# A change to a kernel

A Trainium2 kernel in raw Bass. Each change is traced through the code before it is run; then its result is given, and at the end why.

## The inputs

From the reference program:

~~~python
D_MODEL = 2048
BATCH = 1
SEQ = 256
DEPTH = 2
N_MIXERS = 2
N_POOL_LAYERS = (DEPTH + 1) // 2
N_DSA_LAYERS = DEPTH // 2
POOL_WINDOWS = (2, 4, 8, 16)
N_POOL_GROUPS = 4
POOL_GROUP = D_MODEL // N_POOL_GROUPS
HEAD_DIM = 128
N_HEADS = D_MODEL // HEAD_DIM
N_KV_HEADS = 4
KV_GROUP = N_HEADS // N_KV_HEADS
IDX_HEADS = 16
IDX_DIM = 128
INDEX_TOPK = 256
Q_BLOCK = 128
ROPE_THETA = 500000.0
ROT_DIM = HEAD_DIM // 4
Q_COLS = N_HEADS * HEAD_DIM
K_COLS = N_KV_HEADS * HEAD_DIM
V_COLS = N_KV_HEADS * HEAD_DIM
IQ_COLS = IDX_HEADS * IDX_DIM
IK_COLS = IDX_DIM
IW_COLS = IDX_HEADS
DSA_IN = Q_COLS + K_COLS + V_COLS + IQ_COLS + IK_COLS + IW_COLS
N_MEM = 256
XATTN_HEADS = 4
XATTN_DIM = 128
XATTN_WIDTH = XATTN_HEADS * XATTN_DIM
D_FF = ((8 * D_MODEL + 3 * 256 - 1) // (3 * 256)) * 256
NORM_EPS = 1e-6
kernel_name = "hybrid_pool_dsa_memxattn_block"
_drawn_inputs = setup_inputs
def setup_inputs(seed: int = 0) -> dict:
    key = jax.random.key(seed)
    ks = jax.random.split(key, 16)
    f32 = jnp.float32
    D = D_MODEL
    x = jax.random.normal(ks[0], (BATCH, SEQ, D), f32)
    mem = jax.random.normal(ks[1], (BATCH, N_MEM, D), f32)
    offset = jax.random.randint(ks[2], (BATCH, 1), 0, 4096, dtype=jnp.int32)
    positions = (offset + jnp.arange(SEQ, dtype=jnp.int32)[None, :]).astype(jnp.int32)
    norm_gains = 1.0 + 0.02 * jax.random.normal(ks[3], (DEPTH, 6, D), f32)
    mem_norm = 1.0 + 0.02 * jax.random.normal(ks[4], (D,), f32)
    pool_w = jax.random.normal(ks[5], (N_POOL_LAYERS, N_POOL_GROUPS, POOL_GROUP, POOL_GROUP), f32) * POOL_GROUP ** -0.5
    pool_scale = 1.0 + 0.02 * jax.random.normal(ks[6], (N_POOL_LAYERS, D), f32)
    dsa_w_in = jax.random.normal(ks[7], (N_DSA_LAYERS, D, DSA_IN), f32) * D ** -0.5
    dsa_w_out = jax.random.normal(ks[8], (N_DSA_LAYERS, Q_COLS, D), f32) * Q_COLS ** -0.5
    xattn_wq = jax.random.normal(ks[9], (DEPTH, D, XATTN_WIDTH), f32) * D ** -0.5
    xattn_wkv = jax.random.normal(ks[10], (DEPTH, D, 2 * XATTN_WIDTH), f32) * D ** -0.5
    xattn_wo = jax.random.normal(ks[11], (DEPTH, XATTN_WIDTH, D), f32) * XATTN_WIDTH ** -0.5
    ffn_w_gate_up = jax.random.normal(ks[12], (DEPTH, D, 2 * D_FF), f32) * D ** -0.5
    ffn_w_down = jax.random.normal(ks[13], (DEPTH, D_FF, D), f32) * D_FF ** -0.5
    return {"x": x, "mem": mem, "positions": positions, "norm_gains": norm_gains,
            "mem_norm": mem_norm, "pool_w": pool_w, "pool_scale": pool_scale,
            "dsa_w_in": dsa_w_in, "dsa_w_out": dsa_w_out, "xattn_wq": xattn_wq,
            "xattn_wkv": xattn_wkv, "xattn_wo": xattn_wo,
            "ffn_w_gate_up": ffn_w_gate_up, "ffn_w_down": ffn_w_down}
def setup_inputs(seed=0):
    import zlib
    import numpy as np
    out = dict(_drawn_inputs(seed))
    spreads = {}
    factors = {}
    for name, (base, spread) in spreads.items():
        noise = np.random.default_rng([zlib.crc32(name.encode()), seed]).standard_normal(out[name].shape)
        drawn = base * np.exp(spread * noise) if base else spread * noise
        out[name] = __import__('jax').numpy.asarray(drawn.astype(out[name].dtype))
    for name, factor in factors.items():
        out[name] = (out[name] * factor).astype(out[name].dtype)
    return out
~~~

## The kernel

This version passes the check below. Parts that the changes do not touch are left out, as marked.

~~~python
import numpy as np
import concourse.bass as bass
from concourse import mybir
from contextlib import ExitStack
F32 = mybir.dt.float32
F32R = mybir.dt.float32r
I32 = mybir.dt.int32
ALU = mybir.AluOpType
ACT = mybir.ActivationFunctionType
AX_X = mybir.AxisListType.X
P = 128
T = 256
HALVES = T // P
D = 2048
C = D // P
D_FF = 5632
CF = D_FF // P
LAYERS = 2
POOL_WINDOWS = (2, 4, 8, 16)
REACH = P + max(POOL_WINDOWS)
HEADS, KV_HEADS, IDX_HEADS, X_HEADS = 16, 4, 16, 4
ROT = P // 4
TOPK = T // 4
# ... lines 24 to 26 left out
NEG = -1e30
TAKEN = -3e38
TAKEN_BELOW = -2e38
# ... lines 30 to 36 stand in the diff
DOWN = CF // 2
GLU_GROUPS = D_FF // (2 * P)
OUT_GROUPS = C // BANKS
IDX_UNITS = C // 4
UNITS = (4 * FULL + OUT_GROUPS * PAIR + LAYERS * (FULL + OUT_GROUPS * PAIR + GLU_GROUPS * FULL + OUT_GROUPS * DOWN)
# ... lines 42 to 44 left out
KEYS = P + T
# ... lines 46 to 48 left out
TWO_PI_A = 6.28125
TWO_PI_B = float(np.float32(np.round((2 * np.pi - TWO_PI_A) * 2**21) / 2**21))
TWO_PI_C = float(np.float32(2 * np.pi - TWO_PI_A - TWO_PI_B))
ROUND = 1.5 * 2.0**23
PI_BELOW = 3.1415925
class Plan:
    def __init__(self):
        self.place, self.start, self.end, self.units, self.norm = {}, {}, {}, 0, {}
        self.in_set, self.last, self.pending, self.sum_before = [0, 0], 1, {}, {}
        self.set_before = {}
        self.filled = {}
        self.weights = []
# ... lines 61 to 71 left out
        self.group(("mem_keys", 1), FULL)
        self.cross(0)
# ... lines 74 to 92 stand in the diff
        self.sum_squares("before_cross1")
# ... lines 94 to 103 stand in the diff
        self._put(name)
        self.start[name] = self.units
# ... lines 106 to 113 stand in the diff
        self.set_before[name] = self.in_set[1 - self.last]
        self.pending[1 - self.last] = name
# ... lines 116 to 120 left out
    def ffn(self, l):
        self.group(("glu", l, 0), FULL)
        self.sum_squares(f"before_ffn{l}")
        for g in range(1, GLU_GROUPS):
            self.group(("glu", l, g), FULL)
# ... lines 126 to 133 stand in the diff
Y_ADDED = OUT_GROUPS
Y_SQUARED = OUT_GROUPS - 1 + BANKS
# ... lines 136 to 139 left out
class Seen:
    def __init__(self, eng):
        self.eng, self.count = eng, {}
    def next(self, sem, k=1):
        self.count[sem.name] = self.count.get(sem.name, 0) + k
        self.eng.wait_ge(sem, self.count[sem.name])
def hybrid_trunk(nc, xT, x_tokens, memT, positions, averages, vectors, constants, weights, outT, kv_store):
    plan = Plan()
    place_of, start, end, norm = plan.place, plan.start, plan.end, plan.norm
    ctx = ExitStack()
    with ctx:
        at = [(nc.sbuf_base + 31) // 32 * 32]
        def place(name, shape, dt, offset=None):
# ... lines 153 to 157 left out
        def sem(name):
            return ctx.enter_context(nc.semaphore(name))
        K = 1024
# ... lines 161 to 163 left out
        raw = place("raw", [P, RING, UNIT], F32)
# ... lines 165 to 175 left out
        x_square = place("x_square", [P, HALVES, D], F32, x_at)
        std = place("std", [P, T + HALVES], F32)
        rstd_post = place("rstd_post", [P, T], F32)
        rstd_pre = place("rstd_pre", [P, T + HALVES], F32)
        rstd_mem = place("rstd_mem", [P, T + HALVES], F32)
        hsum = place("hsum", [P, T], F32)
        cos = place("cos", [ROT, T], F32)
        sin = place("sin", [ROT, T], F32)
        iw = place("iw", [P, HALVES, IDX_HEADS], F32)
        x_rstd = place("x_rstd", [P, 3, HALVES], F32)
# ... lines 186 to 191 left out
        top8 = place("top8", [P, HALVES, 8], F32)
# ... lines 193 to 197 left out
        y_ffn = place("y_ffn", [P, C, T], F32, x_at + 16 * K)
# ... lines 199 to 201 left out
        average = place("average", [P, len(POOL_WINDOWS), REACH + P], F32, base + 40 * K)
        mem = place("mem", [P, C, T], F32, base + 48 * K)
        x_tok = place("x_tok", [P, HALVES, D], F32, base + 64 * K)
        ang = place("ang", [ROT, T], F32, base + 32 * K)
        turns_ = place("turns", [ROT, T], F32, base + 33 * K)
        red = place("red", [ROT, 2, T], F32, base + 34 * K)
        pos_i = place("pos_i", [ROT, T], I32, base + 36 * K)
        pos_f = place("pos_f", [ROT, T], F32, base + 37 * K)
# ... lines 210 to 212 left out
        quad = [place(f"quad{n}", [P, BANKS, T], F32, base + 4 * K * n) for n in range(2)]
        keys = place("keys", [P, KV_HEADS, T], F32, base + 8 * K)
        values = place("values", [P, HALVES, KV_HEADS * P], F32, base + 12 * K)
        ik = place("ik", [P, T], F32, base + 16 * K)
        score = place("score", [P, KEYS], F32, base + 17 * K)
        work = place("work", [P, KEYS], F32, base + 18 * K + 512)
        mask = place("mask", [P, KEYS], F32, base + 20 * K)
        swap = place("swap", [ROT, BANKS, T], F32, base + 21 * K + 512)
        masked = place("masked", [P, BANKS, KEYS], F32, base + 26 * K)
        attended = place("attended", [P, HEADS, 2 * T], F32R, base + 32 * K)
        probs = place("probs", [P, BANKS, KEYS], F32, base + 64 * K)
        probsT = place("probsT", [P, BANKS, KEYS], F32, base + 70 * K)
        ps = ctx.enter_context(nc.psum_tensor("ps", [P, 2 * BANKS, 2 * T], F32))
        def const(name):
            return consts[:, CONST_AT[name]:CONST_AT[name] + CONST[name]]
        def bank_set(n):
            return ps[:, BANKS * n:BANKS * n + BANKS, :]
        def banks(name):
# ... lines 231 to 237 stand in the diff
        landed = [sem(f"landed{n}") for n in range(RING)]
        hi_ready = sem("hi_ready")
# ... lines 240 to 250 left out
        x_squared = sem("x_squared")
# ... lines 252 to 259 left out
        q_ready = sem("q_ready")
        relu_ready = sem("relu_ready")
        npeak_ready = sem("npeak_ready")
        scores_added = sem("scores_added")
        exp_ready = sem("exp_ready")
        probs_ready = sem("probs_ready")
# ... lines 266 to 269 left out
        rstd_ready = sem("rstd_ready")
# ... lines 271 to 278 left out
        ang_ready = sem("ang_ready")
        rope_ready = sem("rope_ready")
# ... lines 281 to 287 stand in the diff
        kv_stored = sem("kv_stored")
        kv_loaded = sem("kv_loaded")
        out_done = sem("out_done")
        block = ctx.enter_context(nc.Block())
        def filled(eng, name):
            if name in end:
                eng.wait_ge(units_used, end[name])
            else:
                eng.wait_ge(psum_filled, plan.filled[name])
        def read_out(eng, name):
            which, n = place_of[name]
            eng.wait_ge(set_read[which], n + 1)
        def read_signal(name):
# ... lines 301 to 308 stand in the diff
                    sp.dma_start(raw[:, n, :], weights[bass.ds(i * RING + (RING + n), 1)].squeeze(0)).then_inc(landed[n], 16)
            for n in range(4):
                sp.wait_ge(h_ready, C * (len(MIXED) - 1) + 4 * n + 4)
                sp.dma_start(outT[:, 4 * n:4 * n + 4, :], h[:, 4 * n:4 * n + 4, :]).then_inc(out_done, 16)
            sp.wait_ge(out_done, 16 * 4)
        @block.gpsimd
        def _(pool):
# ... lines 316 to 336 left out
        def _(act):
# ... lines 338 to 347 left out
            def split_until(n):
                while split[0] < min(n, UNITS):
                    split_hi(split[0] // RING * RING, split[0] % RING)
                    split[0] += 1
            def load_table(func):
                n = warmed[0]
                warmed[0] += 1
                nc.scalar.activation(warm[0:1, n:n + 1], ones[0:1, 0:1], func)
# ... lines 356 to 358 left out
            def low_out(name, n=BANKS):
                filled(act, name)
                low_free()
                last_low[0] = name
                nc.scalar.activation(low[:, 0:n, :], banks(name)[:, 0:n, T:2 * T], ACT.Copy).then_inc(low_ready, 1)
            def root(name):
                which, n = norm[name]
                act.wait_ge(ss_ready, n + 1)
                if n:
                    act.wait_ge(rstd_ready, n)
                cols = slice(0 if name in ROW_SUMS else T, T + HALVES if name in TOKEN_SUMS else T)
                nc.scalar.activation(std[:, cols], bank_set(which)[:, BANKS - 1, cols], ACT.Sqrt,
                                     scale=1.0 / D, bias=const("eps")).then_inc(std_ready, 1)
            def output_group(y, name, group, g, gain=None):
# ... lines 373 to 396 left out
                for b in range(BANKS):
# ... lines 398 to 404 left out
                    if b == 1:
                        act.wait_ge(y_added, m * Y_ADDED + OUT_GROUPS - 1)
                    for done in ([], [0], [1, 2], [3])[b]:
# ... lines 408 to 411 left out
                        nc.scalar.activation(sq[:, done, :], y[:, BANKS * g + done, :], ACT.Square).then_inc(y_squared, 1)
            def square_h(src, name, c):
# ... lines 414 to 420 stand in the diff
                                         scale=vec[:, gain, c:c + 1]).then_inc(x_hi_ready, 1)
                    square_h(h[:, c, :], name, c)
# ... lines 423 to 449 stand in the diff
                filled(act, ("means", n))
                for c in range(8 * n, 8 * n + 8):
                    nc.scalar.activation(X[:, c, 0:T], means_at(c), ACT.Copy, scale=vec[:, 0, c:c + 1]).then_inc(x_hi_ready, 1)
# ... lines 453 to 463 stand in the diff
                    ins = nc.scalar.activation((kv, kv1)[l][:, 1, 2 * th:2 * th + 2, :],
                                               banks(("mem_values", l))[:, th, :].rearrange("p (a t) -> p a t", a=2),
# ... lines 466 to 479 stand in the diff
                load_table(ACT.Exp)
                low_out(("cross_q", l))
                name = ("cross", l)
                def head_T_out(hd):
                    act.wait_ge(head_filled, l * len(CROSS) + CROSS.index(("T", hd)) + 1)
                    nc.scalar.activation(xpT[:, hd, :, :], banks(name)[:, hd, :].rearrange("p (m t) -> p m t", m=2),
                                         ACT.Copy).then_inc(head_T, 1)
# ... lines 487 to 489 left out
                for hd in range(X_HEADS):
                    seen.next(npeak_ready)
                    for th in range(HALVES):
                        i = HALVES * hd + th
                        ins = nc.scalar.activation(xp[:, hd, th, :], banks(name)[:, hd, th * T:(th + 1) * T], ACT.Exp,
                                                   scale=cross_scale[:, 0, th:th + 1], bias=npeak[:, i:i + 1],
                                                   accum_out=total[:, i:i + 1])
# ... lines 497 to 505 left out
                if l == 0:
                    split_until(end["mem_keys", 1] + AHEAD)
# ... lines 508 to 515 stand in the diff
                    which, n = place_of["glu", l, g]
                    before, m = place_of["glu", l, g - 1] if g else place_of["cross_out", l, OUT_GROUPS - 1]
                    act.wait_ge(units_used, i * (2 * FULL) + end["glu", l, g])
                    act.wait_ge(set_read[before], i + (m + 1))
                    nc.scalar.activation(low[:, :, :], bank_set(which)[:, :, T:2 * T], ACT.Copy).then_inc(low_ready, 1)
# ... lines 521 to 536 left out
                last_low[0] = "glu", l, GLU_GROUPS - 1
                for g in range(OUT_GROUPS):
# ... lines 539 to 580 stand in the diff
                        b, th = divmod(i, HALVES)
# ... lines 582 to 598 stand in the diff
        @block.vector
        def _(dve):
            seen = Seen(dve)
            split = [0]
            v = nc.vector
            def step(ins):
                ins.then_inc(dve_step, 1)
                seen.next(dve_step)
# ... lines 607 to 610 left out
            def split_until(n):
                while split[0] < min(n, UNITS):
                    split_lo(split[0] // RING * RING, split[0] % RING)
                    split[0] += 1
# ... lines 615 to 629 left out
            def output_group(y, name, group, g, gain=None):
# ... lines 631 to 657 left out
                for b in range(BANKS):
                    seen.next(low_ready)
                    add_bank(b).then_inc(y_ready if b < BANKS - 1 else read_signal(group), 1)
                    if b == 0:
                        add_squares()
                    if b == BANKS - 2:
                        step(v.tensor_tensor(squares[:, 0:2, :], squares[:, 0:2, :], squares[:, 2:4, :], ALU.add))
                        v.tensor_tensor(squares[:, 0, :], squares[:, 0, :], squares[:, 1, :], ALU.add).then_inc(y_added, 1)
                        seen.next(y_added)
                seen.next(y_ready, BANKS - 1)
                read_out(dve, group)
                seen.next(y_squared, BANKS)
            def residual(y, name, gain, next_gain=None, lag=LAG):
                one_over_root(name, rstd_post)
                done = MIXED.index(name) * C
                for c in range(C):
                    if c < DVE_SCALES:
                        step(v.tensor_tensor(y[:, c, :], y[:, c, :], rstd_post[:, :], ALU.mult))
                    else:
                        seen.next(y_scaled)
                    v.scalar_tensor_tensor(h[:, c, :], y[:, c, :], vec[:, gain, c:c + 1], h[:, c, :],
                                           ALU.mult, ALU.add).then_inc(h_ready, 1)
                    if next_gain is None:
                        continue
                    if c:
                        dve.wait_ge(h_ready, done + c)
                        x_low(h[:, c - 1, :], next_gain, c - 1, X)
                    if c == C - 1:
                        dve.wait_ge(h_ready, done + C)
                        x_low(h[:, c, :], next_gain, c, X)
                    if c % 2 and c // 2 >= lag:
                        split_until(split[0] + 1)
            def rotate(q, n):
                src, dst = q[0:ROT], swap[:, 0:n, :]
                step(v.stream_shuffle(dst, src, [(r + ROT // 2) % ROT for r in range(ROT)]))
                step(v.tensor_tensor(dst, dst, over(sin[:, :], n), ALU.mult))
                step(v.tensor_tensor(src, src, over(cos[:, :], n), ALU.mult))
                v.tensor_tensor(src, src, dst, ALU.add).then_inc(q_ready, 1)
# ... lines 696 to 727 stand in the diff
                v.tensor_tensor(keys_out, keys_out, over(rstd_mem[:, 0:T], BANKS), ALU.mult).then_inc(mem_keys_out, 1)
            def means_out(n):
                for c in range(8 * n, 8 * n + 8):
                    x_low(means_at(c), 0, c, X, 2 - c % 2 * 2, read_signal(("means", n)) if c % 8 == 7 else x_ready)
            split_until(end["mem_keys", 0] + AHEAD)
# ... lines 733 to 738 stand in the diff
            for g in range(OUT_GROUPS):
                output_group(y_mix, "mixed0", ("pool", g), g, POOL_SCALE)
            split_until(start["mem_values", 1] + 6)
            residual(y_mix, "mixed0", 1, 2, 1)
            def normalise(p, i, n, signal):
                step(v.reciprocal(rtotal[:, i:i + n], total[:, i:i + n]))
                for i in range(i, i + n):
                    ins = v.tensor_scalar(p(i), p(i), rtotal[:, i:i + 1], None, ALU.mult)
                ins.then_inc(signal, 1)
                seen.next(signal)
            def cross_attention(l):
# ... lines 750 to 774 left out
                for hd in range(X_HEADS):
                    seen.next(att_hi_ready)
                    v.tensor_tensor(X[:, hd, T:2 * T], banks(name)[:, hd, 0:T], X[:, hd, 0:T].bitcast(F32),
                                    ALU.subtract).then_inc(att_ready if hd < X_HEADS - 1 else read_signal(name), 1)
                if l == 0:
                    split_until(end["mem_keys", 1] + AHEAD)
# ... lines 781 to 787 stand in the diff
                def glu(i, g):
                    which, n = place_of["glu", l, g]
# ... lines 790 to 793 left out
                    v.tensor_tensor(gu[:, :, :], out[:, :, 0:T], low[:, :, :], ALU.add).then_inc(set_read[which], 1)
                    dve.wait_ge(set_read[which], i + (n + 1))
# ... lines 796 to 813 left out
                split[0] += (GLU_GROUPS - 2) * FULL
                seen.count["low_ready"] += GLU_GROUPS
# ... lines 816 to 825 stand in the diff
            for th in range(HALVES):
                step(v.tensor_scalar(iw[:, th, :], banks("idx")[:, 1 + th, 0:IDX_HEADS], rstd_pre[:, T + th:T + th + 1], IW_SCALE,
                                     ALU.mult, ALU.mult))
# ... lines 829 to 831 left out
            def heads_out(q, name):
                split_until(end[name] + AHEAD)
# ... lines 834 to 852 stand in the diff
                                ins.then_inc(scores_added, 1)
# ... lines 854 to 870 stand in the diff
                        b, th = divmod(i, HALVES)
                        cols = slice(0, P) if th == 0 else slice(P, KEYS)
                        ins = v.tensor_tensor_reduce(masked[:, b, cols], banks(name)[:, b, cols], mask[:, cols], 1.0, TAKEN,
                                                     ALU.add, ALU.max, peak[:, i:i + 1])
# ... lines 875 to 891 stand in the diff
            residual(y_ffn, "ffn1", 6 + 5)
        @block.tensor
        def _(pe):
            seen = Seen(pe)
            mm = nc.tensor.matmul
            def set_free(name, i=0):
                which, n = place_of[name]
                if n:
                    pe.wait_ge(set_read[which], i + n)
            def sum_squares(name):
                which, n = norm[name]
# ... lines 903 to 955 left out
            def named(name, x, x_wait=None, **more):
                group(name, end[name] - start[name], x, x_wait, **more)
# ... lines 958 to 965 left out
            def token_group(name, x, between={}):
                set_free(name)
                for j in range(FULL):
                    if j in between:
                        between[j]()
                    u = start[name] + j
                    pe.wait_ge(lo_ready, u + 1)
                    for kk in range(2):
                        k = 2 * j + kk
                        w = slice(kk * BANKS * P, (kk + 1) * BANKS * P)
                        ins = tokens_product(lambda th: banks(name)[:, th, :], x(k), w_hi[:, u % RING, w], w_lo[:, u % RING, w],
                                             k == 0, k == C - 1)
                    ins.then_inc(units_used, 1)
            def in_X(k):
# ... lines 980 to 985 stand in the diff
                name = "means", n
                set_free(name)
                if n == 0:
                    pe.wait_ge(average_in, 16)
                    pe.wait_ge(x_normed, HALVES)
                for c in range(8 * n, 8 * n + 8):
                    if c == 8 * n + 6 and name in plan.sum_before:
                        pe.wait_ge(std_ready, norm[plan.sum_before[name]][1] + 1)
# ... lines 994 to 1091 left out
            def query_key(name, q, k):
                set_free(name)
                seen.next(q_ready)
                for b in range(BANKS):
# ... lines 1096 to 1117 stand in the diff
                    ins.then_inc(psum_filled, 1)
                else:
# ... lines 1120 to 1122 left out
                        read_out(pe, "values")
                    for b in range(BANKS):
# ... lines 1125 to 1134 stand in the diff
def _units(w):
    k = w.shape[0] // (2 * P)
    return w.reshape(k, 2, P, BANKS * P).transpose(0, 2, 1, 3).reshape(k, P, UNIT)
def kernel(**inputs):
# ... lines 1139 to 1143 left out
    q, k, v, iq, ik, iw = (w_in[:, x:y] for x, y in zip(edges, edges[1:]))
    W = BANKS * P
# ... lines 1146 to 1150 left out
        cols = lambda w, g: w[:, g * W:(g + 1) * W]
# ... lines 1152 to 1193 left out
    averages = np.zeros((P, len(POOL_WINDOWS), REACH + P), np.float32)
    for n, w in enumerate(POOL_WINDOWS):
        for t_from, cols, at in ((0, slice(0, REACH), slice(0, REACH)), (P, slice(P, T), slice(REACH, REACH + P))):
# ... lines 1197 to 1199 left out
    inv = np.float32(500000.0) ** (-np.arange(0, ROT, 2, dtype=np.float32) / np.float32(ROT))
# ... lines 1201 to 1216 left out
~~~

## The check

Each version is built for the chip and then run in the instruction-level simulator with its race detector on. The run must end, and the outputs must be finite and agree with the reference within bounds. A version can fail by a data race, a semaphore race, a deadlock, NaN or inf, wrong values, a read of memory that it has not written, or a refusal by the build. The simulator fills memory that was never written with NaN and refuses most reads of bytes that still belong to an earlier tile.

## Change 1, to the kernel above

~~~diff
--- before.py
+++ after.py
@@ -30,7 +30,8 @@
 UNIT = 1024
 RING = 4
 AHEAD = 4
-LAG = 3
+LAG = 1
+MEM_PARTS = C // 2
 BANKS = 4
 FULL = C // 2
 PAIR = 2
@@ -74,19 +75,11 @@
         self.ffn(0)
         self.group("idx", IDX_UNITS)
         self.sum_squares("before_mix1")
-        self.group(("iq", 0), FULL)
-        for g in range(1, 4):
-            self.group(("iq", g), FULL)
-            self.turn(("logits", g - 1))
-        self.group("keys", FULL)
-        self.turn(("logits", 3))
-        self.group("values", FULL)
-        for what, g in ATTENTION:
-            if what == "q":
-                self.group(("q", g), FULL)
-            else:
-                self.turn((what, g))
-        for g in range(OUT_GROUPS):
+        for name in SPARSE:
+            self.group(name, FULL)
+            for _, turn in BESIDE.get(name, ()):
+                self.turn(turn, beside=True)
+        for g in range(1, OUT_GROUPS):
             self.group(("att_out", g), FULL)
         self.sum_squares("mixed1")
         self.group(("cross_q", 1), FULL)
@@ -94,10 +87,13 @@
         self.cross(1)
         self.ffn(1)
         assert self.units == UNITS
-    def _put(self, name):
-        self.last = 1 - self.last
-        self.place[name] = self.last, self.in_set[self.last]
-        self.in_set[self.last] += 1
+    def _put(self, name, beside=False):
+        which = 1 - self.last
+        self.place[name] = which, self.in_set[which]
+        self.in_set[which] += 1
+        if beside:
+            return
+        self.last = which
         if self.last in self.pending:
             self.sum_before[name] = self.pending.pop(self.last)
     def group(self, name, units):
@@ -106,8 +102,8 @@
         self.units += units
         self.end[name] = self.units
         self.weights.append((name, units))
-    def turn(self, name):
-        self._put(name)
+    def turn(self, name, beside=False):
+        self._put(name, beside)
         self.filled[name] = len(self.filled) + 1
     def sum_squares(self, name):
         self.norm[name] = 1 - self.last, len(self.norm)
@@ -126,8 +122,14 @@
         for g in range(OUT_GROUPS):
             self.group(("down", l, g), DOWN)
         self.sum_squares(f"ffn{l}")
-ATTENTION = (("q", 0), ("q", 1), ("scores", 0), ("q", 2), ("T", 0), ("scores", 1), ("o", 0), ("q", 3), ("T", 1),
-             ("scores", 2), ("o", 1), ("T", 2), ("scores", 3), ("o", 2), ("T", 3), ("o", 3))
+SPARSE = tuple(("iq", g) for g in range(4)) + ("keys", "values") + tuple(("q", g) for g in range(4)) + (("att_out", 0),)
+BESIDE = {
+    ("iq", 1): ((5, ("logits", 0)),), ("iq", 2): ((5, ("logits", 1)),), ("iq", 3): ((5, ("logits", 2)),),
+    "keys": ((5, ("logits", 3)),), ("q", 1): ((5, ("scores", 0)),),
+    ("q", 2): ((1, ("T", 0)), (3, ("o", 0)), (5, ("scores", 1))),
+    ("q", 3): ((1, ("T", 1)), (3, ("o", 1)), (5, ("scores", 2))),
+    ("att_out", 0): ((1, ("T", 2)), (2, ("o", 2)), (4, ("scores", 3)), (6, ("T", 3)), (6, ("o", 3))),
+}
 SUMS = ("mem", "before_cross0", "before_ffn0", "before_mix1", "before_cross1", "before_ffn1")
 ROW_SUMS = ("mem", "before_ffn0", "before_mix1", "before_ffn1", "mixed0", "crossed0", "ffn0", "mixed1", "crossed1", "ffn1")
 TOKEN_SUMS = ("mem", "before_cross0", "before_mix1", "before_cross1")
@@ -231,7 +233,7 @@
             return bank_set(place_of[name][0])
         def means_at(c):
             return banks(("means", c // 8))[:, c % 8 // 2, c % 2 * T:c % 2 * T + T]
-        probs_before = 0, X_HEADS + HEADS // BANKS
+        probs_before = 0, X_HEADS + 2 * (HEADS // BANKS)
         def over(row, n):
             return row.unsqueeze(1).to_broadcast([row.shape[0], n, T])
         ident, ones, causal = const("ident"), const("ones"), const("causal")
@@ -281,7 +283,7 @@
         dve_step = sem("dve_step")
         consts_in = sem("consts_in")
         pos_in = sem("pos_in")
-        mem_in = [sem(f"mem_in{n}") for n in range(4)]
+        mem_in = [sem(f"mem_in{n}") for n in range(MEM_PARTS)]
         x_in = sem("x_in")
         x_tok_in = [sem(f"x_tok_in{n}") for n in range(HALVES)]
         average_in = sem("average_in")
@@ -301,8 +303,10 @@
             return set_read[place_of[name][0]]
         @block.sync
         def _(sp):
-            for n in range(RING):
-                sp.dma_start(raw[:, n, :], weights[n]).then_inc(landed[n], 16)
+            for n in range(MEM_PARTS):
+                sp.dma_start(mem[:, 2 * n:2 * n + 2, :], memT[:, 2 * n:2 * n + 2, :]).then_inc(mem_in[n], 16)
+                if n < RING:
+                    sp.dma_start(raw[:, n, :], weights[n]).then_inc(landed[n], 16)
             with sp.Fori(0, UNITS // RING - 1) as i:
                 for n in range(RING):
                     sp.wait_ge(lo_ready, i * RING + (n + 1))
@@ -414,7 +418,7 @@
                 if c >= BANKS:
                     act.wait_ge(h_added, C * SUMS.index(name) + c - BANKS + 1)
                 nc.scalar.activation(sq[:, c % BANKS, :], src, ACT.Square).then_inc(h_squared, 1)
-            def residual(gain, name, lag=LAG - 1):
+            def residual(gain, name, lag=LAG + 1):
                 for c in range(C):
                     seen.next(h_ready)
                     nc.scalar.activation(X[:, c, 0:T], h[:, c, :], ACT.Copy,
@@ -423,27 +427,23 @@
                     if c % 2 and c // 2 >= lag:
                         split_until(split[0] + 1)
             act.dma_start(vec[:, :, :], vectors).then_inc(consts_in, 16)
-            for n in range(4):
-                act.dma_start(mem[:, 4 * n:4 * n + 4, :], memT[:, 4 * n:4 * n + 4, :]).then_inc(mem_in[n], 16)
             act.dma_start(consts[:, :], constants).then_inc(consts_in, 16)
             act.dma_start(pos_i[:, :], positions.to_broadcast([ROT, T])).then_inc(pos_in, 16)
-            for th in range(HALVES):
-                act.dma_start(x_tok[:, th, :], x_tokens[:, th, :]).then_inc(x_tok_in[th], 16)
-            act.dma_start(average[:, :, :], averages).then_inc(average_in, 16)
-            act.dma_start(h[:, :, :], xT).then_inc(x_in, 16)
             act.wait_ge(consts_in, 32)
             for c in range(C):
-                if c % 4 == 0:
-                    act.wait_ge(mem_in[c // 4], 16)
+                if c % 2 == 0:
+                    act.wait_ge(mem_in[c // 2], 16)
                 nc.scalar.activation(XM[:, c, 0:T], mem[:, c, :], ACT.Copy,
                                      scale=vec[:, MEM_GAIN, c:c + 1]).then_inc(x_hi_ready, 1)
                 square_h(mem[:, c, :], "mem", c)
                 if c % 2:
                     split_until(c // 2 + 1 if c // 2 < AHEAD else split[0] + 1)
-            for th in range(HALVES):
-                act.wait_ge(x_tok_in[th], 16)
-                nc.scalar.activation(x_square[:, th, :], x_tok[:, th, :], ACT.Square,
-                                     accum_out=x_rstd[:, 0, th:th + 1]).then_inc(x_squared, 1)
+                if c == 1:
+                    for th in range(HALVES):
+                        act.dma_start(x_tok[:, th, :], x_tokens[:, th, :]).then_inc(x_tok_in[th], 16)
+                    act.dma_start(average[:, :, :], averages).then_inc(average_in, 16)
+            act.dma_start(h[:, :, :], xT).then_inc(x_in, 16)
+            load_table(ACT.Sqrt)
             act.wait_ge(x_squared, HALVES)
             nc.scalar.activation(x_rstd[:, 1, :], x_rstd[:, 0, :], ACT.Sqrt, scale=1.0 / D, bias=const("eps")).then_inc(x_std_ready, 1)
             def means_out(n):
@@ -453,11 +453,8 @@
             split_until(end["mem_keys", 0] + AHEAD)
             root("mem")
             low_out(("mem_keys", 0))
-            act.wait_ge(ang_ready, 1)
-            for n, table in enumerate((cos, sin)):
-                nc.scalar.activation(table[:, :], red[:, n, :], ACT.Sin).then_inc(rope_ready, 1)
             means_out(0)
-            def memory_values(l, after):
+            def memory_values(l):
                 filled(act, ("mem_values", l))
                 act.wait_ge(rstd_ready, 1)
                 for th in range(HALVES):
@@ -466,14 +463,17 @@
                                                ACT.Copy, scale=rstd_mem[:, T + th:T + th + 1])
                 ins.then_inc(read_signal(("mem_values", l)), 1)
             split_until(end["mem_values", 0] + AHEAD)
-            memory_values(0, None)
+            memory_values(0)
             means_out(1)
+            act.wait_ge(ang_ready, 1)
+            for n, table in enumerate((cos, sin)):
+                nc.scalar.activation(table[:, :], red[:, n, :], ACT.Sin).then_inc(rope_ready, 1)
             for g in range(OUT_GROUPS):
                 output_group(y_mix, "mixed0", ("pool", g), g, POOL_SCALE)
             split_until(start["mem_values", 1] + 6)
             root("mixed0")
             residual(2, "before_cross0", 0)
-            memory_values(1, None)
+            memory_values(1)
             def cross_attention(l):
                 split_until(end["cross_q", l] + AHEAD)
                 root(f"before_cross{l}")
@@ -508,8 +508,8 @@
                     low_out(("mem_keys", 1))
                 for g in range(OUT_GROUPS):
                     output_group(y_mix, f"crossed{l}", ("cross_out", l, g), g)
+                root(f"crossed{l}")
                 split_until(end["cross_out", l, OUT_GROUPS - 1] + AHEAD)
-                root(f"crossed{l}")
                 residual(6 * l + 4, f"before_ffn{l}")
             def ffn(l):
                 def glu(i, g):
@@ -539,42 +539,26 @@
                     if g == OUT_GROUPS - 1:
                         seen.count["bank_filled"] = seen.count.get("bank_filled", 0) + BANKS - 1
                     output_group(y_ffn, f"ffn{l}", ("down", l, g), g)
+                root(f"ffn{l}")
                 split_until(end["down", l, OUT_GROUPS - 1] + AHEAD)
-                root(f"ffn{l}")
             cross_attention(0)
             act.wait_ge(mem_keys_out, 2)
             read_out(act, ("mem_values", 1))
             act.dma_start(kv_store, kv1[:, :, :, :]).then_inc(kv_stored, 16)
             act.wait_ge(kv_stored, 16)
             ffn(0)
-            residual(6, "before_mix1", C)
+            residual(6, "before_mix1")
             act.dma_start(kv[:, :, :, :], kv_store).then_inc(kv_loaded, 16)
             split_until(end["idx"] + AHEAD)
             root("before_mix1")
             low_out("idx", 1)
-            for g in range(5):
-                name = ("iq", g) if g < 4 else "keys"
-                split_until(end[name] + AHEAD)
-                low_out(name)
-                if g:
-                    name = "logits", g - 1
+            def sparse_turn(name):
+                what, g = name
+                if what == "logits":
                     filled(act, name)
-                    if g > 1:
-                        act.wait_ge(scores_added, g - 1)
+                    if g:
+                        act.wait_ge(scores_added, g)
                     nc.scalar.activation(masked[:, :, :], banks(name)[:, :, 0:KEYS], ACT.Relu, scale=SCALE).then_inc(read_signal(name), 1)
-            load_table(ACT.Exp)
-            split_until(end["values"] + AHEAD)
-            filled(act, "values")
-            act.wait_ge(rstd_ready, norm["before_mix1"][1] + 1)
-            for th in range(HALVES):
-                ins = nc.scalar.activation(values[:, th, :], banks("values")[:, th, :], ACT.Copy,
-                                           scale=rstd_pre[:, T + th:T + th + 1])
-            ins.then_inc(read_signal("values"), 1)
-            for what, g in ATTENTION:
-                name = what, g
-                if what == "q":
-                    split_until(end[name] + AHEAD)
-                    low_out(name)
                 elif what == "scores":
                     seen.next(npeak_ready)
                     for i in range(HALVES * BANKS):
@@ -582,17 +566,34 @@
                         cols = slice(0, P) if th == 0 else slice(P, KEYS)
                         ins = nc.scalar.activation(probs[:, b, cols], masked[:, b, cols], ACT.Exp,
                                                    scale=SCALE, bias=npeak[:, i:i + 1], accum_out=total[:, i:i + 1])
-                    ins.then_inc(exp_ready, 1)
+                        if i % BANKS == BANKS - 1:
+                            ins.then_inc(exp_ready, 1)
                 elif what == "T":
                     filled(act, name)
                     nc.scalar.activation(probsT[:, :, :], banks(name)[:, :, 0:KEYS], ACT.Copy).then_inc(read_signal(name), 1)
                 else:
                     filled(act, name)
                     nc.scalar.activation(attended[:, BANKS * g:BANKS * g + BANKS, 0:T], banks(name)[:, :, 0:T], ACT.Copy).then_inc(att_hi_ready, 1)
+            for name in SPARSE:
+                for unit, turn in BESIDE.get(name, ()):
+                    split_until(start[name] + unit + AHEAD)
+                    sparse_turn(turn)
+                if name == "values":
+                    load_table(ACT.Exp)
+                    split_until(end["values"] + AHEAD)
+                    filled(act, "values")
+                    act.wait_ge(rstd_ready, norm["before_mix1"][1] + 1)
+                    for th in range(HALVES):
+                        ins = nc.scalar.activation(values[:, th, :], banks("values")[:, th, :], ACT.Copy,
+                                                   scale=rstd_pre[:, T + th:T + th + 1])
+                    ins.then_inc(read_signal("values"), 1)
+                elif name != ("att_out", 0):
+                    split_until(end[name] + AHEAD)
+                    low_out(name)
             for g in range(OUT_GROUPS):
                 output_group(y_mix, "mixed1", ("att_out", g), g)
+            root("mixed1")
             split_until(end["att_out", OUT_GROUPS - 1] + AHEAD)
-            root("mixed1")
             residual(6 + 2, "before_cross1")
             cross_attention(1)
             ffn(1)
@@ -696,32 +697,37 @@
                 seen.next(q_ready)
             dve.wait_ge(consts_in, 32)
             for c in range(C):
-                if c % 4 == 0:
-                    dve.wait_ge(mem_in[c // 4], 16)
+                if c % 2 == 0:
+                    dve.wait_ge(mem_in[c // 2], 16)
                 x_low(mem[:, c, :], MEM_GAIN, c, XM)
                 if c % 2:
                     split_until(c // 2 + 1 if c // 2 < AHEAD else split[0] + 1)
+            for th in range(HALVES):
+                dve.wait_ge(x_tok_in[th], 16)
+                v.tensor_tensor_reduce(x_square[:, th, :], x_tok[:, th, :], x_tok[:, th, :], 1.0, 0.0,
+                                       ALU.mult, ALU.add, x_rstd[:, 0, th:th + 1]).then_inc(x_squared, 1)
             dve.wait_ge(x_std_ready, 1)
             step(v.reciprocal(x_rstd[:, 2, :], x_rstd[:, 1, :]))
             for th in range(HALVES):
                 v.tensor_scalar(x_tok[:, th, :], x_tok[:, th, :], x_rstd[:, 2, th:th + 1], None, ALU.mult).then_inc(x_normed, 1)
-            dve.wait_ge(pos_in, 16)
-            step(v.tensor_copy(pos_f[:, :], pos_i[:, :]))
-            step(v.tensor_scalar(ang[:, :], pos_f[:, :], const("inv")[0:ROT, :], None, ALU.mult))
-            for n, quarter in enumerate((0.25, 0.0)):
-                r = red[:, n, :]
-                step(v.tensor_scalar(turns_[:, :], ang[:, :], float(1 / (2 * np.pi)), quarter, ALU.mult, ALU.add))
-                step(v.tensor_scalar(turns_[:, :], turns_[:, :], ROUND, None, ALU.add))
-                step(v.tensor_scalar(turns_[:, :], turns_[:, :], -ROUND, None, ALU.add))
-                step(v.scalar_tensor_tensor(r, turns_[:, :], -TWO_PI_A, ang[:, :], ALU.mult, ALU.add))
-                step(v.scalar_tensor_tensor(r, turns_[:, :], -TWO_PI_B, r, ALU.mult, ALU.add))
-                step(v.scalar_tensor_tensor(r, turns_[:, :], -TWO_PI_C, r, ALU.mult, ALU.add))
-                if quarter:
-                    step(v.tensor_scalar(r, r, float(np.pi / 2), PI_BELOW, ALU.add, ALU.min))
-                else:
-                    step(v.tensor_scalar(r, r, PI_BELOW, None, ALU.min))
-                step(v.tensor_scalar(r, r, -PI_BELOW, None, ALU.max))
-            v.tensor_scalar(red[:, 1, :], red[:, 1, :], const("sign")[0:ROT, :], None, ALU.mult).then_inc(ang_ready, 1)
+            def rotary_angles():
+                dve.wait_ge(pos_in, 16)
+                step(v.tensor_copy(pos_f[:, :], pos_i[:, :]))
+                step(v.tensor_scalar(ang[:, :], pos_f[:, :], const("inv")[0:ROT, :], None, ALU.mult))
+                for n, quarter in enumerate((0.25, 0.0)):
+                    r = red[:, n, :]
+                    step(v.tensor_scalar(turns_[:, :], ang[:, :], float(1 / (2 * np.pi)), quarter, ALU.mult, ALU.add))
+                    step(v.tensor_scalar(turns_[:, :], turns_[:, :], ROUND, None, ALU.add))
+                    step(v.tensor_scalar(turns_[:, :], turns_[:, :], -ROUND, None, ALU.add))
+                    step(v.scalar_tensor_tensor(r, turns_[:, :], -TWO_PI_A, ang[:, :], ALU.mult, ALU.add))
+                    step(v.scalar_tensor_tensor(r, turns_[:, :], -TWO_PI_B, r, ALU.mult, ALU.add))
+                    step(v.scalar_tensor_tensor(r, turns_[:, :], -TWO_PI_C, r, ALU.mult, ALU.add))
+                    if quarter:
+                        step(v.tensor_scalar(r, r, float(np.pi / 2), PI_BELOW, ALU.add, ALU.min))
+                    else:
+                        step(v.tensor_scalar(r, r, PI_BELOW, None, ALU.min))
+                    step(v.tensor_scalar(r, r, -PI_BELOW, None, ALU.max))
+                v.tensor_scalar(red[:, 1, :], red[:, 1, :], const("sign")[0:ROT, :], None, ALU.mult).then_inc(ang_ready, 1)
             def memory_keys(l):
                 keys_out = (kv, kv1)[l][:, 0, :, :]
                 add_low(keys_out, ("mem_keys", l))
@@ -733,6 +739,8 @@
             one_over_root("mem", rstd_mem)
             memory_keys(0)
             means_out(0)
+            split_until(start["mem_values", 0] + 7)
+            rotary_angles()
             split_until(end["mem_values", 0] + AHEAD)
             means_out(1)
             dve.wait_ge(x_in, 16)
@@ -781,7 +789,6 @@
                     memory_keys(1)
                 for g in range(OUT_GROUPS):
                     output_group(y_mix, f"crossed{l}", ("cross_out", l, g), g)
-                split_until(end["cross_out", l, OUT_GROUPS - 1] + AHEAD)
                 residual(y_mix, f"crossed{l}", 6 * l + 3, 6 * l + 4)
             def ffn(l):
                 low_before = seen.count["low_ready"]
@@ -816,10 +823,9 @@
                 dve.wait_ge(hidden_ready, (l + 1) * GLU_GROUPS)
                 for g in range(OUT_GROUPS):
                     output_group(y_ffn, f"ffn{l}", ("down", l, g), g)
-                split_until(end["down", l, OUT_GROUPS - 1] + AHEAD)
             cross_attention(0)
             ffn(0)
-            residual(y_ffn, "ffn0", 5, 6, C)
+            residual(y_ffn, "ffn0", 5, 6)
             split_until(end["idx"] + AHEAD)
             one_over_root("before_mix1", rstd_pre)
             filled(dve, "idx")
@@ -834,19 +840,17 @@
                 add_low(q[:, :, :], name)
                 step(v.tensor_tensor(q[:, :, :], q[:, :, :], over(rstd_pre[:, 0:T], BANKS), ALU.mult))
                 rotate(q, BANKS)
-            def taking(rounds):
-                for _ in range(rounds):
-                    for th, cols in enumerate((slice(0, P), slice(P, KEYS))):
-                        step(v.max(top8[:, th, :], work[:, cols]))
-                        step(v.match_replace(work[:, cols], top8[:, th, :], work[:, cols], TAKEN))
-            step(v.memset(score[:, :], 0.0))
-            for g in range(5):
-                heads_out(quad[g % 2] if g < 4 else keys, ("iq", g) if g < 4 else "keys")
-                if g:
-                    read_out(dve, ("logits", g - 1))
+            def take_8():
+                for th, cols in enumerate((slice(0, P), slice(P, KEYS))):
+                    step(v.max(top8[:, th, :], work[:, cols]))
+                    step(v.match_replace(work[:, cols], top8[:, th, :], work[:, cols], TAKEN))
+            def sparse_turn(name):
+                what, g = name
+                if what == "logits":
+                    read_out(dve, name)
                     for b in range(BANKS):
                         for th, cols in enumerate((slice(0, P), slice(P, KEYS))):
-                            hd = BANKS * (g - 1) + b
+                            hd = BANKS * g + b
                             ins = v.scalar_tensor_tensor(score[:, cols], masked[:, b, cols], iw[:, th, hd:hd + 1], score[:, cols],
                                                          ALU.mult, ALU.add)
                             if th == 1 and b == BANKS - 1:
@@ -854,17 +858,6 @@
                                 seen.next(scores_added)
                             else:
                                 step(ins)
-            split_until(end["keys"] + AHEAD + 2)
-            step(v.tensor_tensor(work[:, :], score[:, :], causal, ALU.add))
-            taking(4)
-            split_until(end["values"] + AHEAD)
-            taking(TOPK // 8 - 4)
-            step(v.tensor_scalar(mask[:, :], work[:, :], TAKEN_BELOW, NEG, ALU.is_gt, ALU.mult))
-            step(v.tensor_tensor(mask[:, :], mask[:, :], causal, ALU.add))
-            for what, g in ATTENTION:
-                name = what, g
-                if what == "q":
-                    heads_out(quad[g % 2], name)
                 elif what == "scores":
                     filled(dve, name)
                     for i in range(HALVES * BANKS):
@@ -875,17 +868,33 @@
                     ins.then_inc(read_signal(name), 1)
                     read_out(dve, name)
                     v.tensor_scalar(npeak[:, :], peak[:, :], -SCALE, None, ALU.mult).then_inc(npeak_ready, 1)
-                    seen.next(exp_ready)
-                    normalise(lambda i: probs[:, i // HALVES, slice(0, P) if i % HALVES == 0 else slice(P, KEYS)], 0, HALVES * BANKS,
-                              probs_ready)
+                    for half in range(2):
+                        seen.next(exp_ready)
+                        normalise(lambda i: probs[:, i // HALVES, slice(0, P) if i % HALVES == 0 else slice(P, KEYS)],
+                                  half * BANKS, BANKS, probs_ready)
                 elif what == "o":
                     seen.next(att_hi_ready)
                     out = attended[:, BANKS * g:BANKS * g + BANKS]
                     v.tensor_tensor(out[:, :, T:2 * T], banks(name)[:, :, 0:T], out[:, :, 0:T].bitcast(F32),
                                     ALU.subtract).then_inc(read_signal(name), 1)
+            step(v.memset(score[:, :], 0.0))
+            for name in SPARSE:
+                for unit, turn in BESIDE.get(name, ()):
+                    split_until(start[name] + unit + AHEAD)
+                    sparse_turn(turn)
+                if name == "values":
+                    step(v.tensor_tensor(work[:, :], score[:, :], causal, ALU.add))
+                    for _ in range(TOPK // 8):
+                        split_until(split[0] + 1)
+                        take_8()
+                    step(v.tensor_scalar(mask[:, :], work[:, :], TAKEN_BELOW, NEG, ALU.is_gt, ALU.mult))
+                    step(v.tensor_tensor(mask[:, :], mask[:, :], causal, ALU.add))
+                elif name == "keys":
+                    heads_out(keys, name)
+                elif name[0] in ("iq", "q"):
+                    heads_out(quad[name[1] % 2], name)
             for g in range(OUT_GROUPS):
                 output_group(y_mix, "mixed1", ("att_out", g), g)
-            split_until(end["att_out", OUT_GROUPS - 1] + AHEAD)
             residual(y_mix, "mixed1", 6 + 1, 6 + 2)
             cross_attention(1)
             ffn(1)
@@ -980,6 +989,8 @@
                 return X[:, k, :]
             def in_XM(k):
                 return XM[:, k, :]
+            def in_attended(k):
+                return attended[:, k, :]
             def next_x(k):
                 seen.next(x_ready)
             def means(n):
@@ -1096,22 +1107,15 @@
                     mm(banks(name)[:, b, 0:P], q[:, b, 0:P], k[:, 0:P], start=True, stop=True)
                     ins = mm(banks(name)[:, b, P:KEYS], q[:, b, P:T], k, start=True, stop=True)
                 ins.then_inc(psum_filled, 1)
-            seen.next(q_ready)
-            for g in range(5):
-                named(("iq", g) if g < 4 else "keys", in_X)
-                if g:
-                    query_key(("logits", g - 1), quad[(g - 1) % 2], ik[:, :])
-            seen.next(q_ready)
-            token_group("values", in_X)
-            for what, g in ATTENTION:
-                name = what, g
-                if what == "q":
-                    named(name, in_X)
+            def sparse_turn(name):
+                what, g = name
+                if what == "logits":
+                    query_key(name, quad[g % 2], ik[:, :])
                 elif what == "scores":
                     query_key(name, quad[g % 2], keys[:, g, :])
                 elif what == "T":
                     set_free(name)
-                    pe.wait_ge(probs_ready, probs_before[0] + X_HEADS + g + 1)
+                    pe.wait_ge(probs_ready, probs_before[0] + X_HEADS + 2 * (g + 1))
                     for b in range(BANKS):
                         for n in range(KEYS // P):
                             ins = nc.tensor.transpose(banks(name)[:, b, n * P:n * P + P], probs[:, b, n * P:n * P + P], ident)
@@ -1125,10 +1129,23 @@
                         mm(banks(name)[:, b, 0:T], values[:, 0, g * P:g * P + P], probsT[:, b, 0:T], start=True, stop=False)
                         ins = mm(banks(name)[:, b, P:T], values[:, 1, g * P:g * P + P], probsT[:, b, T:KEYS], start=False, stop=True)
                     ins.then_inc(psum_filled, 1)
-            read_out(pe, ("o", 3))
-            read_out(pe, ("o", 2))
-            for g in range(OUT_GROUPS):
-                named(("att_out", g), lambda k: attended[:, k, :], bank_by_bank=g == OUT_GROUPS - 1)
+            for name in SPARSE:
+                beside = {}
+                for unit, turn in BESIDE.get(name, ()):
+                    beside.setdefault(unit, []).append(turn)
+                between = {unit: lambda turns=turns: [sparse_turn(turn) for turn in turns] for unit, turns in beside.items()}
+                if name == ("iq", 1):
+                    seen.next(q_ready)
+                if name == ("q", 1):
+                    seen.next(q_ready)
+                if name == "values":
+                    token_group(name, in_X, between)
+                elif name[0] == "att_out":
+                    named(name, in_attended, lambda k: read_out(pe, ("o", k // BANKS)) if k % BANKS == 0 else None, between=between)
+                else:
+                    named(name, in_X, between=between)
+            for g in range(1, OUT_GROUPS):
+                named(("att_out", g), in_attended, bank_by_bank=g == OUT_GROUPS - 1)
             sum_squares("mixed1")
             cross_attention(1)
             ffn(1)
~~~

### Trace

1. Hunks in order.
- Constants: `LAG` goes from 3 to 1, and `MEM_PARTS = 8` is new.
- Plan: the sparse section becomes `SPARSE` with `BESIDE` turns. `_put(..., beside)` places a turn in the other bank set and keeps `last`.
- `probs_before` becomes (0, 4 + 8). `mem_in` becomes 8 semaphores, and the sync queue loads mem.
- ScalarE: `lag=LAG + 1`, mem and x DMAs moved, `load_table(ACT.Sqrt)` added, Sin moved, `root` moved before `split_until`. `residual(6, "before_mix1", C)` loses its `C`, and there is a new sparse loop with two `exp_ready` per scores turn.
- VectorE: squares of `x_tok` by `tensor_tensor_reduce`, `rotary_angles` later, pre-residual `split_until` removed, `residual(y_ffn, "ffn0", 5, 6, C)` loses its `C`, and there is a new sparse loop.
- TensorE: turns run `between` units, and att_out 0 waits per head group.

2. Bank sets. With iq0 on set s, iq1 goes to 1-s and logits0 beside it to s; iq2 then goes to s. `set_free` for logits0 waits for iq0's read, and iq2 waits for logits0's Relu. At the end, with att_out0 on a, T2, o2, scores3, T3 and o3 go to 1-a, and att_out1 follows there. `plan.filled` is numbered group by group in `BESIDE` order, which is the order in which TensorE increments `psum_filled`. The numbering holds.

3. `q_ready` order. VectorE produces ik, iq0..iq3, keys, q0..q3. TensorE takes one before iq1 (ik), then logits0..2, logits3 beside keys, one before q1 (keys), then scores0 (q0). The counts 1 to 7 pair up. Is quad[0] overwritten by iq2 while logits0 reads it? VectorE runs `read_out(dve, name)` for logits0 before `heads_out(quad[0], ("iq", 2))`, so no.

4. Halved exponentials. `exp_ready` rises at i = 3 and i = 7, and `normalise` takes totals 0..3, then 4..7. Its probs blocks are b 0,1 and then b 2,3, disjoint from what ScalarE is still writing. T waits for `X_HEADS + 2 * (g + 1)`: 6, 8, 10, 12, which matches two signals per group. ScalarE waits for T g to be filled before it writes probs for scores g+1. The new counts close.

5. att_out0. Unit 6 starts at k = 12; `between[6]` issues T3 and o3 first, then k = 12 waits for o3's read. o2 is issued at unit 2 and needed at k = 8, unit 4. No wait precedes its producer.

6. Startup. `tensor_tensor_reduce` has the argument form already used for `peak`; the operands are fp32 SBUF. Both halves signal `x_squared`, ScalarE waits for 2 before Sqrt, and VectorE waits for `x_std_ready` before it overwrites `x_tok`. X is written by ScalarE only after that Sqrt, so `x_square` at `x_at` is ordered. The width of `warm`, which the added `load_table` indexes, is in left-out lines.

7. Residual splits in the ordinary case, next group FULL. Let E be the end of the finished group. ScalarE first runs `split_until(E + AHEAD)`, so its `split[0]` is E+4. In the loop, at odd c = 2m+1 with m ≥ 2, it splits unit E+m+2. The ring has 4 slots (`w_hi[:, u % RING, w]`), so the slot is free only once unit E+m-2 has been used. That unit reads k up to 2(m-2)+1 = 2m-3, already copied by ScalarE at c = 2m+1. VectorE splits one unit per odd c from m = 1, and if it begins at E it has unit E+m-2 by c = 2m-1. Where VectorE begins after `output_group` is left out; nothing printed blocks this case.

8. The same question for the ffn0 residual: is the next group FULL? The plan has `self.ffn(0)`, then `self.group("idx", IDX_UNITS)` with `IDX_UNITS = C // 4` = 4. So 16 contraction chunks lie in 4 units, about four chunks per unit. The old call passed `C` as lag, and c//2 never exceeds 7, so no split took place inside that loop. Now ScalarE's lag is 2 and VectorE's is 1.

9. Hand run on ScalarE, E = end of ("down", 0, 3). Before the loop, `split_until(end["down", l, OUT_GROUPS - 1] + AHEAD)` takes E..E+3, which is all of idx.
- c = 5: unit E+4 needs idx unit 0 used, chunks 0..3. Those are available.
- c = 7: unit E+5 needs idx unit 1, chunks 4..7. ScalarE has just written chunk 7, and VectorE can make its low part at c = 8. It can pass.
- c = 9: unit E+6 goes into the slot of E+2, so idx unit 2 must be used, chunks 8..11. ScalarE has written only X chunks 0..9. Chunks 10 and 11 come from later trips of this very loop: `nc.scalar.activation(X[:, c, 0:T], h[:, c, :], ACT.Copy, ...)`.
So ScalarE waits for TensorE, TensorE waits for chunk 10, and chunk 10 waits for ScalarE.

10. Could a different packing of idx escape? The unit layout is in left-out lines, so take the weakest claim: the whole idx group needs all 16 chunks. At c = 11 ScalarE splits E+7, in the slot of E+3, the last idx unit. At c = 13 it splits E+8, in the slot of E+4, the first iq0 unit, which TensorE issues after idx. By c = 13 at the latest the wait needs chunks 14 and 15, not yet written. The cycle is there under any packing.

11. Could the split proceed without that wait? The body of `split_hi` is left out. In the passing version a slot of `w_hi` cannot be refilled before its unit is multiplied without destroying operands; the ring index printed in `token_group` shows four slots only, and the split calls elsewhere run at most AHEAD = 4 ahead of used units. So the wait exists there. VectorE cannot help: its `x_low` of chunk 10 follows ScalarE's high part.

12. Weighing. The sparse interleave, the halved softmax and the startup moves close on printed lines. Unseen are the width of `warm` and whether `group` takes `between`. The ffn0 residual forms a closed wait cycle independent of timing: ScalarE at c = 9 (13 at the latest) needs idx units that need chunks it has yet to write. The forecast is a hang after the first feed-forward block.

Verdict before the run: it deadlocks (chance of passing: 7 in 100).

### Result

The version deadlocked.

~~~text
DeadlockException: Deadlock detected!
simulate(): machine quiescent with 45 timeline(s) still parked — deadlock:
  core 0 I-11972: parked on SemWait { wait: SyncWait { sync_type: semaphore, id: 105, ant_name: Some("lo_ready"), wait_mode: sem_ge_reg, wait_value: None, wait_reg: Some("SP_tmp_150") }, receive_overhead_ns: 0 }
  core 0 I-1614: parked on SemWait { wait: SyncWait { sync_type: semaphore, id: 106, ant_name: Some("units_used"), wait_mode: sem_ge_imm, wait_value: Some(323), wait_reg: None }, receive_overhead_ns: 8 }
  core 0 I-3874: parked on SemWait { wait: SyncWait { sync_type: semaphore, id: 124, ant_name: Some("x_hi_ready"), wait_mode: sem_ge_imm, wait_value: Some(75), wait_reg: None }, receive_overhead_ns: 7 }
  core 0 I-394: parked on SemWait { wait: SyncWait { sync_type: semaphore, id: 122, ant_name: Some("h_squared"), wait_mode: sem_ge_imm, wait_value: Some(59), wait_reg: None }, receive_overhead_ns: 8 }
[cut]
~~~

## Trying a fix

Step 9 found this fault: with E = 320, `units_used` 323 is ScalarE's c = 9 wait for idx unit 2. `x_hi_ready` 75 and `h_squared` 59 both lack chunk 10. The message is cut. Both engines' ffn0 residuals need lag `C` again.

~~~diff
--- before.py
+++ after.py
@@ -548,5 +548,5 @@
             act.wait_ge(kv_stored, 16)
             ffn(0)
-            residual(6, "before_mix1")
+            residual(6, "before_mix1", C)
             act.dma_start(kv[:, :, :, :], kv_store).then_inc(kv_loaded, 16)
             split_until(end["idx"] + AHEAD)
@@ -826,5 +826,5 @@
             cross_attention(0)
             ffn(0)
-            residual(y_ffn, "ffn0", 5, 6)
+            residual(y_ffn, "ffn0", 5, 6, C)
             split_until(end["idx"] + AHEAD)
             one_over_root("before_mix1", rstd_pre)
~~~

With lag `C` no split stands between the 16 chunks; both engines split afterwards through `split_until(end["idx"] + AHEAD)`. Restoring ScalarE alone would likely leave VectorE waiting for the high part of unit E+4 while ScalarE waits for later `h_ready`. The earlier residuals ran through with the new lags. The remaining risk is the sparse section, which the run never reached: its turns and counts close on printed lines, but `group` and `output_group` are partly left out. Chance of passing: 72 in 100.

The patched version passed the check.

The pass confirms the cure: with lag `C` no split can wait between chunk copies. It gives up VectorE's idx splits inside this loop, and perhaps adds more order than needed there, so that both lags must be `C` is not shown; the VectorE edit was not tested alone and rests on left-out split positions. "The earlier residuals ran through with the new lags" is false: mixed0's lags are explicit and unchanged, and ScalarE's default stayed at 2 (`LAG - 1` with 3, `LAG + 1` with 1), so of those only VectorE's lag for crossed0 was new, 1 in place of 3. The patched version was not run on a chip.

## Why change 1 failed

The rule is that of the code's four-slot ring: a unit may be split only once the unit four before it has been multiplied, so the chunks that unit needs must be written by then. In the passing kernel the `C` as lag protected these lines, since `c // 2` stays below it.

By the code, the same semaphores would hang a chip (not run).

The trace in hindsight. The forecast was right, and step 9 decided it: "unit E+6 goes into the slot of E+2, so idx unit 2 must be used".

Step 8's packing, "about four chunks per unit", and step 11's slot wait rested on left-out lines; the message supports both. Step 7's start of VectorE's splits and step 6's width of `warm` were also unseen. The build was accepted and the run reached before_mix1, so `warm` raised no refusal. The sparse interleave lies after the stall, so the failing run did not test it; the patched version keeps those lines and passes, which bears out steps 2 to 5.

To carry over. When weight prefetch is moved into the loop that produces the operands, divide the contraction chunks by the next group's units: with a four-slot ring and a four-unit group of 16 chunks, each split beyond that group may wait for chunks the same loop has yet to write.
